# A change to a kernel

A Trainium2 kernel in Tile. Each change is traced through the code before it is run; then its result is given, and at the end why.

## The inputs

From the reference program:

~~~python
D_MODEL = 1024
BATCH = 1
SEQ = 256
DEPTH = 2
N_EVEN = (DEPTH + 1) // 2
N_ODD = DEPTH // 2
HEAD_DIM = 64
CONV_W = 3
A_W = D_MODEL // 2
B_W = D_MODEL - A_W
POOL_WINDOWS = (2, 4, 8, 16)
N_POOL = len(POOL_WINDOWS)
POOL_G = B_W // N_POOL
EV_IN_W = 3 * A_W + B_W
MIX_W = A_W + B_W
H_FOX = D_MODEL // (2 * HEAD_DIM)
H_MOBA = D_MODEL // (2 * HEAD_DIM)
H_ATT = H_FOX + H_MOBA
ATT_W = H_ATT * HEAD_DIM
OD_IN_W = 3 * ATT_W + H_FOX
ATTN_SCALE = HEAD_DIM ** -0.5
FOX_Q_BLOCK = 128
MOBA_BLOCK = 256
MOBA_TOPK = 3
MOBA_Q_CHUNK = 32
T5_BUCKETS = 32
T5_MAX_DIST = 128
FORGET_BIAS_INIT = 2.0
D_FF = 2816
RMS_EPS = 1e-6
DEPTH_2 = 1
N_SB_HEADS = 8
N_DIFF_HEADS = 4
N_DIFF_MAPS = 2 * N_DIFF_HEADS
SB_WIDTH = N_SB_HEADS * HEAD_DIM
DIFF_V_DIM = 2 * HEAD_DIM
DIFF_WIDTH = N_DIFF_HEADS * DIFF_V_DIM
DIFF_QK_WIDTH = N_DIFF_MAPS * HEAD_DIM
MIX_WIDTH = SB_WIDTH + DIFF_WIDTH
IN_PROJ_WIDTH = 3 * SB_WIDTH + 2 * DIFF_QK_WIDTH + DIFF_WIDTH
CONV_WIDTH = 3
PLE_DIM = 256
def setup_inputs(seed=0):
    out = dict(first_inputs(seed))
    for name, value in second_inputs(seed + 1).items():
        if name != "x":
            out[name + "_2"] = value
    return out
def setup_inputs(seed=0):
    import zlib
    import numpy as np
    out = dict(_drawn_inputs(seed))
    spreads = {}
    factors = {'ffn_conv_b': 5.917,
     'lambda_q1_2': 6.802,
     'lambda_k1_2': 5.757,
     'lambda_q2_2': 171.904,
     'g_subln_2': 2.678,
     'conv_b_2': 4.535,
     'g_ple_2': 24.791,
     'lambda_k2_2': 64.0}
    for name, (base, spread) in spreads.items():
        noise = np.random.default_rng([zlib.crc32(name.encode()), seed]).standard_normal(out[name].shape)
        drawn = base * np.exp(spread * noise) if base else spread * noise
        out[name] = jnp.asarray(drawn.astype(out[name].dtype))
    for name, factor in factors.items():
        out[name] = (out[name] * factor).astype(out[name].dtype)
    return out
~~~

## The kernel

This version passes the check below.

~~~python
import math
from contextlib import ExitStack
import numpy as np
import concourse.bass as bass
import concourse.tile as tile
from concourse import mybir
from concourse._compat import with_exitstack
F32 = mybir.dt.float32
F32R = mybir.dt.float32r
AF = mybir.ActivationFunctionType
OP = mybir.AluOpType
PSUM = bass.MemoryType.PSUM
DRAM = bass.MemoryType.DRAM
P = 128
S = 256
D = 1024
KC = D // P
D_FF = 2816
NJ = D_FF // P
EPS = 1e-6
BIG = 1e30
VB = 344
LAMBDA_INIT = 0.8 - 0.6 * math.exp(-0.3 * 0)
LAG = 2
TAIL = 3
AHEAD = 5
RAW_BUFS = 4
W_BUFS = 8
WAVE = 4
AFTER_FFN = [0, 2, 4, 6, 1, 3, 5, 7]
def ffn_order():
    steps = []
    held = NJ - TAIL - 2
    for j in range(NJ):
        steps.append(("in", j))
        if LAG <= j < held + LAG:
            steps.append(("out", j - LAG))
    return steps + [("out", j) for j in range(held, NJ)]
def unit_list():
    u = []
    def col(name, sel, c):
        u.append(("col", name, sel, c, 1024))
    def ffn(w_in, w_out, sel):
        for kind, j in ffn_order():
            if kind == "in":
                col(w_in, sel, j * P)
                col(w_in, sel, D_FF + j * P)
            else:
                u.append(("row", w_out, sel, j * P, 1024))
    for g in range(4):
        col("ev_w_in", 0, 1536 + g * P)
    for c in range(4):
        for s in (1, 2, 0):
            col("ev_w_in", 0, s * 512 + c * P)
    for n in range(KC):
        col("ev_w_out", 0, n * P)
    ffn("ffn_w_in", "ffn_w_out", 0)
    for b in (2, 0, 1):
        for k0, k1 in ((0, 3), (3, 6), (6, 8)):
            u.append(("vcol", "od_w_in", 0, (2048 + b * VB, VB, k0, k1), (k1 - k0) * VB))
    for i in range(8):
        col("od_w_in", 0, i * P)
        col("od_w_in", 0, 1024 + i * P)
    for n in range(KC):
        col("od_w_out", 0, n * P)
    ffn("ffn_w_in", "ffn_w_out", 1)
    for c0 in (2560, 1024):
        for k0 in range(0, KC, 2):
            u.append(("vcol", "w_in_2", 0, (c0, 512, k0, k0 + 2), 1024))
    for i in range(4):
        col("w_in_2", 0, 1536 + i * P)
        col("w_in_2", 0, 2048 + i * P)
    for i in range(4):
        col("w_in_2", 0, i * P)
        col("w_in_2", 0, 512 + i * P)
    for n in range(KC):
        col("w_o_2", 0, n * P)
    ffn("w_up_2", "w_down_2", 0)
    for n in range(KC):
        if n % 4 == 0:
            u.append(("proj", "w_ple_proj_2", 0, n, 1024))
        col("w_ple_gate_2", 0, n * P)
    return u
UNITS = unit_list()
def block_list():
    sizes = [1, 1, 1, 1]
    blocks, i = [], 0
    while i < len(UNITS):
        n = sizes[len(blocks)] if len(blocks) < len(sizes) else 2
        blocks.append(list(range(i, min(i + n, len(UNITS)))))
        i += n
    return blocks
BLOCKS = block_list()
def pack_weights(inp):
    out = np.empty(P * sum(u[4] for u in UNITS), np.float32)
    at = 0
    for blk in BLOCKS:
        parts = []
        for i in blk:
            kind, name, sel, c, n = UNITS[i]
            w = inp[name][sel]
            if kind == "col":
                a = w.reshape(KC, P, -1)[:, :, c:c + P].transpose(1, 0, 2)
            elif kind == "vcol":
                c0, wd, k0, k1 = c
                a = w.reshape(KC, P, -1)[k0:k1, :, c0:c0 + wd].transpose(1, 0, 2)
            elif kind == "row":
                a = w[c:c + P]
            else:
                a = w.reshape(2, P, KC, P)[:, :, c:c + 4].transpose(1, 2, 0, 3)
            parts.append(a.reshape(P, n))
        b = np.concatenate(parts, axis=1)
        out[at:at + b.size] = b.reshape(-1)
        at += b.size
    return out
SMALL = {}
def small_layout():
    at = 0
    for name, n in (("g_mix0", 8), ("evc", 12), ("pscale", 4), ("g_mix1", 8), ("g_ffn0", 8), ("g_ffn1", 8),
                    ("g_fin1", 8), ("g_attn2", 8), ("g_ffn2", 8), ("g_ple2", 8), ("g_fin2", 8),
                    ("cw0", 66), ("cb0", 22), ("cw1", 66), ("cb1", 22), ("cw2", 132), ("cb2", 44), ("gsub", 1),
                    ("bf", 8), ("lam", 256)):
        SMALL[name] = (at, n)
        at += n
    return at
N_SMALL = small_layout()
def pack_small(inp):
    out = np.empty((P, N_SMALL), np.float32)
    def put(name, a):
        at, n = SMALL[name]
        out[:, at:at + n] = a
    def vec(a):
        return a.reshape(-1, P).T
    def conv(a):
        return a.reshape(3, -1, P).transpose(2, 1, 0).reshape(P, -1)
    put("g_mix0", vec(inp["mix_norm_g"][0]))
    put("g_mix1", vec(inp["mix_norm_g"][1]))
    put("g_ffn0", vec(inp["ffn_norm_g"][0]))
    put("g_ffn1", vec(inp["ffn_norm_g"][1]))
    put("g_fin1", vec(inp["final_norm_g"]))
    put("g_attn2", vec(inp["g_attn_2"][0]))
    put("g_ffn2", vec(inp["g_ffn_2"][0]))
    put("g_ple2", vec(inp["g_ple_2"][0]))
    put("g_fin2", vec(inp["g_final_2"]))
    put("evc", conv(inp["ev_conv_w"][0]))
    put("pscale", vec(inp["ev_pool_scale"][0]))
    for l in range(2):
        put(f"cw{l}", conv(inp["ffn_conv_w"][l]))
        put(f"cb{l}", vec(inp["ffn_conv_b"][l]))
    put("cw2", conv(inp["conv_w_2"][0]))
    put("cb2", vec(inp["conv_b_2"][0]))
    put("gsub", vec(inp["g_subln_2"][0]))
    put("bf", inp["od_b_f"][0][None, :])
    put("lam", np.concatenate([inp[f"lambda_{n}_2"][0] for n in ("q1", "k1", "q2", "k2")])[None, :])
    return out
CONST = {}
def const_layout():
    at = 0
    for name, n in (("ident", 128), ("triu", 128), ("trin", 128), ("cmask", 256), ("smask", 384), ("icnt", 64)):
        CONST[name] = (at, n)
        at += n
    return at
N_CONST = const_layout()
def bucket(d):
    if d < 16:
        return max(d, 0)
    return min(16 + int(math.log(d / 16) / math.log(128 / 16) * 16), 31)
def pack_const():
    out = np.zeros((P, N_CONST), np.float32)
    def put(name, a):
        at, n = CONST[name]
        out[:, at:at + n] = a
    i, j = np.arange(P)[:, None], np.arange(P)[None, :]
    put("ident", (i == j))
    put("triu", (i <= j))
    put("trin", -(i > j).astype(np.float32))
    above = np.where(j <= i, 0.0, BIG)
    put("cmask", np.concatenate([np.zeros((P, P)), above], axis=1))
    past = np.where(i < j, 0.0, -BIG)
    put("smask", np.concatenate([past, np.zeros((P, P)), past], axis=1))
    ic = np.array([[1.0 / min(t + 1, w) for t in range(16)] for w in (2, 4, 8, 16)], np.float32)
    put("icnt", ic.reshape(1, 64))
    hot = np.zeros((40, 384), np.float32)
    for m in range(383):
        d = 255 - m
        if d >= 0:
            hot[bucket(d), m] = -1.0
        else:
            hot[32:40, m] = BIG
    return out, hot
@with_exitstack
def body(ctx: ExitStack, tc, x_t, p_t, wts, small, const, hot, poolw, rel, out):
    nc = tc.nc
    cp = ctx.enter_context(tc.tile_pool(name="consts", bufs=1))
    raw = ctx.enter_context(tc.tile_pool(name="raw", bufs=RAW_BUFS))
    wp = ctx.enter_context(tc.tile_pool(name="wp", bufs=W_BUFS))
    act = ctx.enter_context(tc.tile_pool(name="act", bufs=1))
    work = ctx.enter_context(tc.tile_pool(name="work", bufs=2))
    tiny = ctx.enter_context(tc.tile_pool(name="tiny", bufs=4))
    psum = ctx.enter_context(tc.tile_pool(name="psum", bufs=1, space=PSUM))
    dram = ctx.enter_context(tc.tile_pool(name="dram", bufs=1, space=DRAM))
    V, A, T, G = nc.vector, nc.scalar, nc.tensor, nc.gpsimd
    def mm_bank():
        return psum.tile([P, 512], F32, name="mm", bufs=3)
    def acc_bank():
        return psum.tile([P, 512], F32, name="acc", bufs=4)
    def pv_bank():
        return psum.tile([P, 512], F32, name="pv", bufs=1)
    def chunk_tile(name, bufs):
        return work.tile([P, 384], F32, name=name, bufs=bufs)
    def l_tile():
        return chunk_tile("L", 4)
    def e_tile():
        return chunk_tile("E", 4)
    def m_tile():
        return chunk_tile("fm", 2)
    def y_tile():
        return work.tile([P, S], F32, name="fy", bufs=2)
    def pair_tile():
        return work.tile([P, 2, S], F32, name="ug", bufs=3)
    def halves(bank):
        return bank.rearrange("p (a s) -> p a s", a=2)
    A.preload_act_table(AF.Silu)
    h = act.tile([P, KC, S], F32, name="h")
    sm = cp.tile([P, N_SMALL], F32, name="sm")
    cn = cp.tile([P, N_CONST], F32, name="cn")
    hotb = cp.tile([32, 384], F32, name="hotb")
    hotm = cp.tile([8, 384], F32, name="hotm")
    relt = cp.tile([32, 16], F32, name="relt")
    poolt = cp.tile([P, 4 * P], F32, name="poolt")
    g0 = cp.tile([P, 8], F32, name="g0")
    nc.sync.dma_start(g0, small[:, 0:8])
    nc.sync.dma_start(h[:, 0:4], x_t[:, 0:4])
    def late_loads(stage):
        if stage == 0:
            nc.sync.dma_start(h[:, 4:8], x_t[:, 4:8])
        elif stage == 1:
            nc.scalar.dma_start(sm, small)
            nc.scalar.dma_start(cn, const)
            nc.scalar.dma_start(poolt, poolw)
        else:
            nc.scalar.dma_start(hotb, hot[0:32])
            nc.scalar.dma_start(hotm, hot[32:40])
            nc.scalar.dma_start(relt, rel)
    def sv(name, i=None):
        at, m = SMALL[name]
        return sm[:, at:at + m] if i is None else sm[:, at + i:at + i + 1]
    def cv(name):
        at, m = CONST[name]
        return cn[:, at:at + m]
    ident = cv("ident")
    ones = cp.tile([P, P], F32, name="ones")
    V.memset(ones, 1.0)
    nones = cp.tile([P, P], F32, name="nones")
    V.memset(nones, -1.0)
    mh = cp.tile([P, 2], F32, name="mh")
    G.memset(mh, -0.5)
    state = {"unit": 0, "split": 0, "blk": 0, "at": 0}
    rawt, split = {}, {}
    block_of = {i: b for b, blk in enumerate(BLOCKS) for i in blk}
    def load_block():
        b = state["blk"]
        n = sum(UNITS[i][4] for i in BLOCKS[b])
        t = raw.tile([P, 2 * 1032], F32, name="raw")
        cuts = (0, 512, n) if b == 0 else (0, n)
        for c0, c1 in zip(cuts, cuts[1:]):
            nc.sync.dma_start(t[:, c0:c1], bass.AP(tensor=wts.tensor, offset=wts.offset + state["at"] + c0,
                                                   ap=[[n, P], [1, c1 - c0]]))
        if b == 0:
            late_loads(0)
        elif b == 2:
            late_loads(1)
        at = 0
        for i in BLOCKS[b]:
            rawt[i] = t[:, at:at + UNITS[i][4]]
            at += UNITS[i][4]
        state["at"] += P * n
        state["blk"] += 1
    def split_unit():
        i = state["split"]
        while state["blk"] <= min(block_of[i] + RAW_BUFS - 1, len(BLOCKS) - 1):
            load_block()
        state["split"] += 1
        n = UNITS[i][4]
        r = rawt.pop(i)
        hi = wp.tile([P, 1032], F32R, name="whi")
        lo = wp.tile([P, 1032], F32R, name="wlo")
        cuts = (0, 512, n) if i < 2 else (0, n)
        for c0, c1 in zip(cuts, cuts[1:]):
            A.copy(hi[:, c0:c1], r[:, c0:c1])
            V.tensor_tensor(lo[:, c0:c1], r[:, c0:c1], hi[:, c0:c1].bitcast(F32), op=OP.subtract)
        split[i] = (hi, lo)
    def take(kind, name):
        i = state["unit"]
        assert UNITS[i][0] == kind and UNITS[i][1] == name, (UNITS[i], kind, name)
        state["unit"] += 1
        while state["split"] <= min(i + AHEAD, len(UNITS) - 1):
            split_unit()
        return split.pop(i)
    started = {}
    def mm3(ps, bank, ahi, alo, bhi, blo, last=False):
        for n, (a, b) in enumerate(((ahi, bhi), (ahi, blo), (alo, bhi))):
            first = id(bank) not in started
            started[id(bank)] = bank
            T.matmul(ps, a, b, start=first, stop=last and n == 2, skip_group_check=True)
    xhi = act.tile([P, KC, S], F32R, name="xhi")
    xlo = act.tile([P, KC, S], F32R, name="xlo")
    yhi = act.tile([P, KC, S], F32R, name="yhi")
    ylo = act.tile([P, KC, S], F32R, name="ylo")
    def put_x(c, g):
        A.activation(xhi[:, c], h[:, c], AF.Copy, scale=g[:, c:c + 1])
        V.scalar_tensor_tensor(xlo[:, c], h[:, c], g[:, c:c + 1], xhi[:, c].bitcast(F32), op0=OP.mult,
                               op1=OP.subtract)
    def put_y(c, src, tiles=None):
        a, b = tiles or (yhi[:, c], ylo[:, c])
        A.copy(a, src)
        V.tensor_tensor(b, src, a.bitcast(F32), op=OP.subtract)
    def square_sum(chunks, scale=None):
        s = work.tile([P, S], F32, name="ssum")
        for i, c in enumerate(chunks):
            q = s if i == 0 else work.tile([P, S], F32, name="sq")
            if scale is None:
                A.activation(q, h[:, c], AF.Square)
            else:
                A.activation(q, h[:, c], AF.Square, scale=scale[:, c:c + 1])
            if i:
                V.tensor_tensor(s, s, q, op=OP.add)
        return s
    def mean_cols(sums, size, eps=EPS):
        pn = pv_bank()
        for t in range(2):
            for i, s in enumerate(sums):
                T.matmul(pn[:, 2 * t:2 * t + 2], s[:, t * P:(t + 1) * P], ones[:, 0:2], start=i == 0,
                         stop=i == len(sums) - 1)
        m = tiny.tile([P, 2], F32, name="mcol")
        V.tensor_scalar(m, pn[:, 0:4:2], 1.0 / size, eps, op0=OP.mult, op1=OP.add)
        return m
    def rsqrt_cols(m):
        r = tiny.tile([P, 2], F32, name="rcol")
        G.tensor_tensor(r, m, mh, op=OP.pow)
        return r
    def rows_of(r, dst, neg=None):
        pr = pv_bank()
        for t in range(2):
            T.matmul(pr[:, t * P:(t + 1) * P], r[:, t:t + 1].to_broadcast([P, P]), ident, start=True, stop=True)
        if neg is not None:
            A.activation(neg, pr[:, :S], AF.Copy, scale=-0.125)
        A.copy(dst, pr[:, :S])
    def norm_cols(chunks):
        return rsqrt_cols(mean_cols([square_sum(chunks)], D))
    def row_tile():
        return work.tile([P, 2, S], F32, name="rrow", bufs=2)
    def project(name, n, bank, order=range(KC), by_unit=False):
        ws = [take("col", name) for _ in range(n)]
        last = order[-1]
        todo = [(k, i) for i in range(n) for k in order] if by_unit else [(k, i) for k in order for i in range(n)]
        for k, i in todo:
            hi, lo = ws[i]
            mm3(bank[:, i * S:(i + 1) * S], bank, hi[:, k * P:(k + 1) * P], lo[:, k * P:(k + 1) * P],
                xhi[:, k], xlo[:, k], last=k == last)
    def shifted(dst, src, w, b=None):
        if b is None:
            A.activation(dst, src, AF.Copy, scale=w[:, 2:3])
        else:
            A.activation(dst, src, AF.Identity, scale=w[:, 2:3], bias=b)
        V.scalar_tensor_tensor(dst[:, 1:], src[:, :S - 1], w[:, 1:2], dst[:, 1:], op0=OP.mult, op1=OP.add)
        V.scalar_tensor_tensor(dst[:, 2:], src[:, :S - 2], w[:, 0:1], dst[:, 2:], op0=OP.mult, op1=OP.add)
    def finish(n, ps, g):
        V.tensor_tensor(h[:, n], ps, h[:, n], op=OP.add)
        if g is not None:
            put_x(n, g)
    class OutProject:
        def __init__(self, name, g, order):
            self.name, self.g, self.order = name, g, order
            self.banks, self.ws, self.at = None, None, 0
        def piece(self):
            if self.banks is None:
                self.banks = [mm_bank() for _ in range(WAVE // 2)]
                self.ws = [take("col", self.name) for _ in range(WAVE)]
            k = self.order[self.at]
            self.at += 1
            for n in range(WAVE):
                hi, lo = self.ws[n]
                b = self.banks[n // 2]
                mm3(b[:, (n % 2) * S:(n % 2 + 1) * S], b, hi[:, k * P:(k + 1) * P], lo[:, k * P:(k + 1) * P],
                    yhi[:, k], ylo[:, k], last=self.at == KC)
        def rest(self):
            while self.at < KC:
                self.piece()
            for n in range(WAVE):
                finish(n, self.banks[n // 2][:, (n % 2) * S:(n % 2 + 1) * S], self.g)
            for n in range(WAVE, KC):
                b = acc_bank()
                hi, lo = take("col", self.name)
                for k in range(KC):
                    mm3(b[:, :S], b, hi[:, k * P:(k + 1) * P], lo[:, k * P:(k + 1) * P], yhi[:, k], ylo[:, k],
                        last=k == KC - 1)
                finish(n, b[:, :S], self.g)
    def ffn(l, w_in, w_out, order, g, after_first=None):
        two = l == 2
        rr = row_tile()
        accs = [acc_bank() for _ in range(4)]
        banks, tail, r = {}, [], None
        def elementwise(j):
            bank = banks.pop(j)
            ug = pair_tile()
            V.tensor_tensor(ug, halves(bank), rr[:, 1:2].to_broadcast([P, 2, S]), op=OP.mult)
            a = l_tile()[:, :S]
            cw = sv(f"cw{l}")
            shifted(a, ug[:, 0], cw[:, 3 * j:3 * j + 3], sv(f"cb{l}", j))
            val = ug[:, 1]
            if two:
                val = e_tile()[:, :S]
                shifted(val, ug[:, 1], cw[:, 3 * (NJ + j):3 * (NJ + j) + 3], sv(f"cb{l}", NJ + j))
            z = m_tile()[:, :S]
            A.activation(z, a, AF.Gelu_apprx_tanh if two else AF.Silu)
            y = y_tile()
            V.tensor_tensor(y, z, val, op=OP.mult)
            put_y(j % KC, y)
        def product(j, w, n, last):
            bank = accs[n // 2]
            hi, lo = w
            mm3(bank[:, (n % 2) * S:(n % 2 + 1) * S], bank, hi[:, n * P:(n + 1) * P], lo[:, n * P:(n + 1) * P],
                yhi[:, j % KC], ylo[:, j % KC], last=last)
        for kind, j in ffn_order():
            if kind == "in":
                banks[j] = mm_bank()
                project(w_in, 2, banks[j], order=order)
                if j == 0:
                    r = norm_cols(order)
                    if after_first:
                        after_first()
                    continue
                if j == 1:
                    rows_of(r, rr[:, 1])
                    elementwise(0)
                elementwise(j)
            else:
                w = take("row", w_out)
                if j < NJ - TAIL:
                    for n in range(KC):
                        product(j, w, n, False)
                else:
                    tail.append((j, w))
        for n in AFTER_FFN:
            for j, w in tail:
                product(j, w, n, j == NJ - 1)
            finish(n, accs[n // 2][:, (n % 2) * S:(n % 2 + 1) * S], g)
    load_block()
    for c in range(KC):
        put_x(c, g0)
    rr = row_tile()
    banks = []
    for i in range(2):
        b = mm_bank()
        project("ev_w_in", 2, b, by_unit=i == 0)
        banks.append(b)
        if i == 0:
            r = norm_cols(range(KC))
        else:
            rows_of(r, rr[:, 1])
            late_loads(2)
    pooled = []
    def pool_inputs(g2):
        u2 = pair_tile()
        V.tensor_tensor(u2, halves(banks[g2]), rr[:, 1:2].to_broadcast([P, 2, S]), op=OP.mult)
        for i in range(2):
            gi = 2 * g2 + i
            w = 2 << gi
            u = cur = u2[:, i]
            step = 1
            while step < w:
                nxt = l_tile()[:, :S]
                A.copy(nxt[:, :step], cur[:, :step])
                V.tensor_tensor(nxt[:, step:], cur[:, step:], cur[:, :S - step], op=OP.add)
                cur = nxt
                step *= 2
            pp = chunk_tile("pt", 4)[:, :S]
            V.tensor_tensor(pp[:, :16], cur[:, :16], cv("icnt")[:, 16 * gi:16 * gi + 16], op=OP.mult)
            V.tensor_tensor(pp[:, :16], pp[:, :16], u[:, :16], op=OP.subtract)
            V.scalar_tensor_tensor(pp[:, 16:], cur[:, 16:], 1.0 / w, u[:, 16:], op0=OP.mult, op1=OP.subtract)
            pooled.append(pp)
    def pool_outputs(gi):
        pb = pv_bank()
        T.matmul(pb[:, :S], poolt[:, gi * P:(gi + 1) * P], pooled[gi], start=True, stop=True)
        y = y_tile()
        V.tensor_scalar(y, pb[:, :S], sv("pscale", gi), None, op0=OP.mult)
        put_y(4 + gi, y)
    def gated(c, b1, b2):
        cvt = pair_tile()
        V.tensor_tensor(cvt, halves(b1), rr[:, 1:2].to_broadcast([P, 2, S]), op=OP.mult)
        pr = m_tile()[:, :S]
        V.tensor_tensor(pr, cvt[:, 0], cvt[:, 1], op=OP.mult)
        a = l_tile()[:, :S]
        shifted(a, pr, sv("evc")[:, 3 * c:3 * c + 3])
        gb = e_tile()[:, :S]
        V.tensor_tensor(gb, b2[:, :S], rr[:, 1], op=OP.mult)
        y = y_tile()
        V.tensor_tensor(y, gb, a, op=OP.mult)
        put_y(c, y)
    pool_inputs(0)
    for c in range(4):
        b1, b2 = mm_bank(), acc_bank()
        project("ev_w_in", 2, b1)
        project("ev_w_in", 1, b2)
        if c == 0:
            pool_inputs(1)
        gated(c, b1, b2)
        if c >= 1:
            for gi in ((0, 1), (2, 3), ())[c - 1]:
                pool_outputs(gi)
    tables = dram.tile([2, 8, P, 384], F32, name="tables")
    for i in range(2):
        pb = pv_bank()
        T.matmul(pb[:8, :384], relt[:, 8 * i:8 * i + 8], hotb, start=True, stop=True)
        tb = work.tile([8, 384], F32, name="tb", bufs=1)
        V.tensor_tensor(tb, pb[:8, :384], hotm, op=OP.add)
        nc.scalar.dma_start(tables[i], tb[:, None, :].to_broadcast([8, P, 384]))
    def window_tile():
        return act.tile([P, 2, S], F32, name="win", bufs=3)
    def window(i, c):
        t = window_tile()
        src = tables[i, 2 * c]
        nc.scalar.dma_start(t, bass.AP(tensor=src.tensor, offset=src.offset + 127,
                                       ap=[[383, P], [384 * P, 2], [1, S]]))
        return t
    OutProject("ev_w_out", sv("g_ffn0"), [4, 5, 6, 7, 0, 1, 2, 3]).rest()
    ffn(0, "ffn_w_in", "ffn_w_out", list(range(KC)), sv("g_mix1"))
    def values(name, blocks, width, units, order, after):
        for b in range(blocks):
            banks = [mm_bank() if b % 2 == 0 else acc_bank() for _ in range(2)]
            for k0, k1 in units:
                hi, lo = take("vcol", name)
                for k in range(k0, k1):
                    o = (k - k0) * width
                    for t in range(2):
                        mm3(banks[t][:, :width], banks[t], xhi[:, order[k], t * P:(t + 1) * P],
                            xlo[:, order[k], t * P:(t + 1) * P], hi[:, o:o + width], lo[:, o:o + width],
                            last=k == KC - 1)
            after(b, banks)
    class Chunk:
        due = (5, 12, 14)
        due_last = (5, 10, 13)
        def __init__(self, i, name, rr, v):
            self.i, self.name, self.rr, self.v = i, name, rr, v
        def half(self, i):
            if i == 0:
                self.bank = mm_bank()
            hi, lo = take("col", self.name)
            for k in range(KC):
                mm3(self.bank[:, i * S:(i + 1) * S], self.bank, hi[:, k * P:(k + 1) * P], lo[:, k * P:(k + 1) * P],
                    xhi[:, k], xlo[:, k], last=k == KC - 1)
            if i == 1:
                self.qk = pair_tile()
                V.tensor_tensor(self.qk, halves(self.bank), self.rr, op=OP.mult)
    def attend(chunks, out_project):
        n = len(chunks)
        todo = []
        for c, ch in enumerate(chunks):
            for s, d in enumerate(ch.due_last if c == n - 1 else ch.due):
                todo.append((4 * c + d, c, s))
        todo.sort()
        t, nxt = 0, 0
        while todo:
            if nxt < 2 * n:
                chunks[nxt // 2].half(nxt % 2)
                nxt += 1
                t += 2
            else:
                if out_project.at < KC - 1:
                    out_project.piece()
                t += 1
            while todo and todo[0][0] <= t:
                _, c, s = todo.pop(0)
                chunks[c].steps[s]()
        out_project.rest()
    def logits(qk):
        pss = [acc_bank(), acc_bank()]
        for c0, c1, n in ((0, 128, 128), (128, 384, 256)):
            for a in range(2):
                sl = slice(64 * a, 64 * a + 64)
                T.matmul(pss[a][:, c0:c1], qk[sl, 0, c0:c0 + 128], qk[sl, 1, 0:n], start=True, stop=True)
        return pss
    def exps(ps, b0, b1):
        L = l_tile()
        mn = tiny.tile([P, 2], F32, name="mn", bufs=6)
        V.tensor_tensor_reduce(L[:, 0:128], ps[:, 0:128], b0, 1.0, 3e38, OP.add, OP.min, mn[:, 0:1])
        V.tensor_tensor_reduce(L[:, 128:384], ps[:, 128:384], b1, 1.0, 3e38, OP.add, OP.min, mn[:, 1:2])
        E = e_tile()
        den = tiny.tile([P, 2], F32, name="den", bufs=6)
        A.activation(E[:, 0:128], L[:, 0:128], AF.Exp, bias=mn[:, 0:1], scale=-1.0, accum_out=den[:, 0:1])
        A.activation(E[:, 128:384], L[:, 128:384], AF.Exp, bias=mn[:, 1:2], scale=-1.0, accum_out=den[:, 1:2])
        rd = tiny.tile([P, 2], F32, name="rd", bufs=6)
        V.reciprocal(rd, den)
        return E, rd
    def normalise(E, rd):
        V.tensor_scalar(E[:, 0:128], E[:, 0:128], rd[:, 0:1], None, op0=OP.mult)
        V.tensor_scalar(E[:, 128:384], E[:, 128:384], rd[:, 1:2], None, op0=OP.mult)
        return E
    def transposed(E):
        pt = acc_bank()
        for i in range(3):
            T.transpose(pt[:, i * P:(i + 1) * P], E[:, i * P:(i + 1) * P], ident)
        w = chunk_tile("pt", 4)
        A.copy(w, pt[:, :384])
        return w
    def weigh(pb, ws, v, c0, n):
        for cs, ks, t in (((0, 256), (0, 256), 0), ((128, 256), (256, 384), 1)):
            for a, w in enumerate(ws):
                T.matmul(pb[n * a:n * a + n, cs[0]:cs[1]], v[:, t, c0 + n * a:c0 + n * a + n], w[:, ks[0]:ks[1]],
                         start=t == 0, stop=t == 1, skip_group_check=True)
    v1 = act.tile([P, 2, D], F32, name="v")
    zf = tiny.tile([P, 2, 8], F32, name="zf", bufs=1)
    lf = tiny.tile([P, 2, 8], F32, name="lf", bufs=1)
    fq = tiny.tile([P, 2, 8], F32, name="fq", bufs=1)
    fscr = dram.tile([8, S], F32, name="fscr")
    rr = row_tile()
    got = {}
    def forget_rates():
        e = tiny.tile([P, 2, 8], F32, name="lfe", bufs=1)
        V.scalar_tensor_tensor(e, zf, -1.0, zf, op0=OP.mult, op1=OP.min)
        A.activation(e, e, AF.Exp)
        A.activation(e, e, AF.Ln, bias=1.0)
        V.scalar_tensor_tensor(lf, zf, 0.0, e, op0=OP.min, op1=OP.subtract)
    def forget_sums():
        triu = cv("triu")
        pb = pv_bank()
        T.matmul(pb[:8, 0:128], lf[:, 0], triu, start=True, stop=True)
        T.matmul(pb[:8, 128:256], lf[:, 1], triu, start=True, stop=False, skip_group_check=True)
        T.matmul(pb[:8, 128:256], lf[:, 0], ones, start=False, stop=True, skip_group_check=True)
        fr = work.tile([8, S], F32, name="tb", bufs=1)
        V.tensor_copy(fr, pb[:8, :256])
        nc.scalar.dma_start(fscr, fr)
        pc = pv_bank()
        T.matmul(pc[:, 0:8], triu, lf[:, 0], start=True, stop=True)
        T.matmul(pc[:, 8:16], triu, lf[:, 1], start=True, stop=False, skip_group_check=True)
        T.matmul(pc[:, 8:16], ones, lf[:, 0], start=False, stop=True, skip_group_check=True)
        V.tensor_copy(fq, pc[:, 0:16].rearrange("p (a s) -> p a s", a=2))
    def forget_rows(c):
        t = window_tile()
        src = fscr[2 * c]
        nc.scalar.dma_start(t, bass.AP(tensor=src.tensor, offset=src.offset, ap=[[0, P], [1, 2 * S]]))
        return t
    def after_values1(b, banks):
        at, n = ((2 * VB, D - 2 * VB), (0, VB), (VB, VB))[b]
        if b == 0:
            A.preload_act_table_set("natural_log_exp_and_others")
            got["r"] = norm_cols(AFTER_FFN)
        r = got["r"]
        for t in range(2):
            if b == 0:
                V.scalar_tensor_tensor(zf[:, t], banks[t][:, n:n + 8], r[:, t:t + 1], sv("bf"), op0=OP.mult,
                                       op1=OP.add)
            A.activation(v1[:, t, at:at + n], banks[t][:, :n], AF.Copy, scale=r[:, t:t + 1])
        if b == 0:
            forget_rates()
        elif b == 1:
            rows_of(r, rr[:, 1], rr[:, 0])
            forget_sums()
    values("od_w_in", 3, VB, ((0, 3), (3, 6), (6, 8)), list(range(KC)), after_values1)
    class Soft(Chunk):
        def __init__(self, *args):
            super().__init__(*args)
            self.steps = (self.scores, self.turn, self.mix)
            self.b = forget_rows(self.i) if self.i < 2 else None
        def scores(self):
            b = self.b or (forget_rows(self.i) if self.i < 4 else window(0, self.i - 4))
            self.E = []
            for a, ps in enumerate(logits(self.qk)):
                if self.i < 4:
                    hd = 2 * self.i + a
                    fm = m_tile()
                    cm = cv("cmask")
                    V.scalar_tensor_tensor(fm[:, 0:128], b[:, a, 0:128], fq[:, 0, hd:hd + 1], cm[:, 128:256],
                                           op0=OP.subtract, op1=OP.add)
                    V.scalar_tensor_tensor(fm[:, 128:384], b[:, a], fq[:, 1, hd:hd + 1], cm, op0=OP.subtract,
                                           op1=OP.add)
                    b0, b1 = fm[:, 0:128], fm[:, 128:384]
                else:
                    b0, b1 = b[:, a, 128:256], b[:, a]
                self.E.append(normalise(*exps(ps, b0, b1)))
        def turn(self):
            self.w = [transposed(E) for E in self.E]
        def mix(self):
            pb = pv_bank()
            weigh(pb, self.w, self.v, 2 * self.i * 64, 64)
            put_y(self.i, pb[:, :S])
    attend([Soft(i, "od_w_in", rr, v1) for i in range(8)], OutProject("od_w_out", sv("g_ffn1"), list(range(KC))))
    gfa = cp.tile([P, 8], F32, name="gfa")
    gs8 = cp.tile([P, 1], F32, name="gs8")
    nlam = cp.tile([P, 1], F32, name="nlam")
    def make_lambda():
        V.tensor_tensor(gfa, sv("g_fin1"), sv("g_attn2"), op=OP.mult)
        V.tensor_scalar(gs8, sv("gsub"), 1.0 - LAMBDA_INIT, None, op0=OP.mult)
        lm = sv("lam")
        ls = tiny.tile([P, 2], F32, name="ls", bufs=1)
        for i in range(2):
            lj = tiny.tile([P, 64], F32, name="lj", bufs=1)
            V.tensor_tensor(lj, lm[:, 128 * i:128 * i + 64], lm[:, 128 * i + 64:128 * i + 128], op=OP.mult)
            V.tensor_reduce(ls[:, i:i + 1], lj, mybir.AxisListType.X, OP.add)
        A.activation(ls, ls, AF.Exp)
        V.tensor_tensor(nlam, ls[:, 1:2], ls[:, 0:1], op=OP.subtract)
        V.tensor_scalar(nlam, nlam, LAMBDA_INIT, None, op0=OP.subtract)
    make_lambda()
    ffn(1, "ffn_w_in", "ffn_w_out", list(range(KC)), gfa)
    rr = row_tile()
    r1w = work.tile([P, S], F32, name="r1w", bufs=1)
    v2 = act.tile([P, 2, D], F32, name="v")
    def after_values2(b, banks):
        if b == 0:
            A.preload_act_table_set("natural_log_exp_and_others")
            r1 = norm_cols(AFTER_FFN)
            m2 = mean_cols([square_sum(AFTER_FFN, sv("g_fin1"))], D, 0.0)
            q1 = tiny.tile([P, 2], F32, name="q1")
            V.tensor_tensor(q1, r1, r1, op=OP.mult)
            V.tensor_tensor(q1, q1, m2, op=OP.mult)
            V.tensor_scalar(q1, q1, EPS, None, op0=OP.add)
            r12 = tiny.tile([P, 2], F32, name="r12")
            V.tensor_tensor(r12, r1, rsqrt_cols(q1), op=OP.mult)
            got["r"], got["r1"] = r12, r1
        r = got["r"]
        at = 512 * (1 - b)
        for t in range(2):
            A.activation(v2[:, t, at:at + 512], banks[t], AF.Copy, scale=r[:, t:t + 1])
        if b == 1:
            rows_of(r, rr[:, 1], rr[:, 0])
    values("w_in_2", 2, 512, tuple((k, k + 2) for k in range(0, KC, 2)), list(range(KC)), after_values2)
    class Diff(Chunk):
        due = (5, 12, 14, 16, 18)
        def __init__(self, *args):
            super().__init__(*args)
            self.steps = (self.scores, self.turn, self.mix, self.norm, self.scale)
        def scores(self):
            if self.i == 0:
                rows_of(got["r1"], r1w)
            w = window(1, self.i)
            (E0, d0), (E1, d1) = [exps(ps, w[:, a, 128:256], w[:, a]) for a, ps in enumerate(logits(self.qk))]
            V.tensor_scalar(d1, d1, nlam, None, op0=OP.mult)
            normalise(E0, d0)
            for sl, t in ((slice(0, 128), 0), (slice(128, 384), 1)):
                V.scalar_tensor_tensor(E0[:, sl], E1[:, sl], d1[:, t:t + 1], E0[:, sl], op0=OP.mult, op1=OP.add)
            self.E = E0
        def turn(self):
            self.w = transposed(self.E)
        def mix(self):
            pb = pv_bank()
            weigh(pb, [self.w], self.v, 512 + self.i * P, P)
            self.o = y_tile()
            V.tensor_copy(self.o, pb[:, :S])
            self.q = work.tile([P, S], F32, name="sq")
            A.activation(self.q, self.o, AF.Square)
        def norm(self):
            self.r = rsqrt_cols(mean_cols([self.q], P))
        def scale(self):
            rw = m_tile()[:, :S]
            rows_of(self.r, rw)
            V.scalar_tensor_tensor(self.o, self.o, gs8, rw, op0=OP.mult, op1=OP.mult)
            put_y(4 + self.i, self.o)
            for c in (2 * self.i, 2 * self.i + 1):
                V.scalar_tensor_tensor(h[:, c], h[:, c], sv("g_fin1", c), r1w, op0=OP.mult, op1=OP.mult)
    class Stick(Chunk):
        def __init__(self, *args):
            super().__init__(*args)
            self.steps = (self.scores, self.between, self.mix)
        def scores(self):
            self.lb, self.nl = [], []
            pss = [acc_bank(), acc_bank()]
            for s in range(2):
                for a in range(2):
                    sl = slice(64 * a, 64 * a + 64)
                    q, k = self.qk[sl, 0], self.qk[sl, 1]
                    if s == 0:
                        T.matmul(pss[a][:, 0:256], k[:, 0:128], q, start=True, stop=True)
                    else:
                        T.matmul(pss[a][:, 256:384], k[:, 128:256], q[:, 128:256], start=True, stop=True)
            for ps in pss:
                z = l_tile()
                V.scalar_tensor_tensor(z, ps[:, :384], -1.0, cv("smask"), op0=OP.mult, op1=OP.add)
                e = m_tile()
                V.scalar_tensor_tensor(e, z, -1.0, z, op0=OP.mult, op1=OP.min)
                A.activation(e, e, AF.Exp)
                A.activation(e, e, AF.Ln, bias=1.0)
                lb = e_tile()
                V.scalar_tensor_tensor(lb, z, 0.0, e, op0=OP.min, op1=OP.subtract)
                V.scalar_tensor_tensor(z, z, 0.0, e, op0=OP.max, op1=OP.add)
                self.lb.append(lb)
                self.nl.append(z)
        def between(self):
            self.w = []
            trin = cv("trin")
            for lb, nl in zip(self.lb, self.nl):
                ps = acc_bank()
                T.matmul(ps[:, 0:256], trin, nl[:, 0:256], start=True, stop=False, skip_group_check=True)
                T.matmul(ps[:, 128:256], nones, nl[:, 256:384], start=False, stop=True, skip_group_check=True)
                T.matmul(ps[:, 256:384], trin, nl[:, 256:384], start=False, stop=True, skip_group_check=True)
                V.tensor_tensor(lb, ps[:, :384], lb, op=OP.add)
                w = chunk_tile("pt", 4)
                A.activation(w, lb, AF.Exp)
                self.w.append(w)
        def mix(self):
            pb = pv_bank()
            weigh(pb, self.w, self.v, 2 * self.i * 64, 64)
            put_y(self.i, pb[:, :S])
    attend([Diff(i, "w_in_2", rr, v2) for i in range(4)] + [Stick(i, "w_in_2", rr, v2) for i in range(4)],
           OutProject("w_o_2", sv("g_ffn2"), [4, 5, 6, 7, 0, 1, 2, 3]))
    ph = act.tile([P, 4, S], F32R, name="v")
    phi, plo = ph[:, 0:2], ph[:, 2:4]
    def load_p():
        t = window_tile()
        nc.scalar.dma_start(t, p_t)
        for k in range(2):
            put_y(k, t[:, k], (phi[:, k], plo[:, k]))
    ffn(2, "w_up_2", "w_down_2", list(range(KC)), sv("g_ple2"), load_p)
    rr = row_tile()
    res = act.tile([P, 2, D], F32, tag="yhi")
    outs = [acc_bank() for _ in range(4)]
    banks = {}
    pw, r, s7 = None, None, None
    def gate(n):
        bank = banks.pop(n)
        z = l_tile()[:, :S]
        V.tensor_tensor(z, bank[:, :S], rr[:, 1], op=OP.mult)
        A.activation(z, z, AF.Sigmoid)
        V.tensor_tensor(z, bank[:, S:], z, op=OP.mult)
        finish(n, z, None)
    def turned(n):
        hg = y_tile()
        V.tensor_scalar(hg, h[:, n], sv("g_fin2", n), None, op0=OP.mult)
        for t in range(2):
            T.transpose(outs[2 * t + n // 4][:, (n % 4) * P:(n % 4 + 1) * P], hg[:, t * P:(t + 1) * P], ident)
    for n in range(KC):
        if n % 4 == 0:
            pw = take("proj", "w_ple_proj_2")
        banks[n] = bank = mm_bank()
        for k in range(2):
            o = ((n % 4) * 2 + k) * P
            mm3(bank[:, S:2 * S], bank, pw[0][:, o:o + P], pw[1][:, o:o + P], phi[:, k], plo[:, k], last=k == 1)
        project("w_ple_gate_2", 1, bank, order=AFTER_FFN if n == 0 else range(KC))
        if n == 0:
            r = norm_cols(AFTER_FFN)
            continue
        if n == 2:
            rows_of(r, rr[:, 1])
            gate(0)
            gate(1)
        if n >= 2:
            gate(n)
        if n >= 4:
            turned(n - 4)
    for n in range(4, 7):
        turned(n)
    s = square_sum(range(7))
    q = work.tile([P, S], F32, name="sq")
    A.activation(q, h[:, 7], AF.Square)
    turned(7)
    r = rsqrt_cols(mean_cols([s, q], D))
    for b in range(2):
        for t in range(2):
            dst = res[:, t, 512 * b:512 * b + 512]
            if t == 0:
                A.activation(dst, outs[2 * t + b], AF.Copy, scale=r[:, t:t + 1])
            else:
                V.tensor_scalar(dst, outs[2 * t + b], r[:, t:t + 1], None, op0=OP.mult)
            nc.sync.dma_start(out[t * P:(t + 1) * P, 512 * b:512 * b + 512], dst)
def kernel(**inputs):
    import concourse.bacc as _bacc
    from concourse.bass_utils import run_bass_kernel_spmd as _run
    inp = {k: np.asarray(v) for k, v in inputs.items()}
    c, hot = pack_const()
    arrays = {
        "x_t": np.ascontiguousarray(inp["x"][0].T.reshape(KC, P, S).transpose(1, 0, 2)),
        "p_t": np.ascontiguousarray(inp["p_2"][0, 0].T.reshape(2, P, S).transpose(1, 0, 2)),
        "wts": pack_weights(inp),
        "small": pack_small(inp),
        "const": c,
        "hot": hot,
        "poolw": np.ascontiguousarray(inp["ev_pool_w"][0].transpose(1, 0, 2).reshape(P, 4 * P)),
        "rel": np.ascontiguousarray(np.concatenate([inp["rel_bias"], inp["rel_bias_2"]], axis=1)),
    }
    nc = _bacc.Bacc("TRN2", target_bir_lowering=False, num_devices=1)
    args = [nc.dram_tensor(f"in_{k}_dram", a.shape, mybir.dt.from_np(a.dtype), kind="ExternalInput").ap()
            for k, a in arrays.items()]
    args.append(nc.dram_tensor("out_0_dram", (S, D), F32, kind="ExternalOutput").ap())
    with tile.TileContext(nc) as tc:
        body(tc, *args)
    r = _run(nc, [{f"in_{k}_dram": a for k, a in arrays.items()}], core_ids=[0])
    return np.asarray(r.results[0]["out_0_dram"]).reshape(1, S, D)
~~~

## The check

Each version is built for the chip and then run in the instruction-level simulator with its race detector on. The run must end, and the outputs must be finite and agree with the reference within bounds. A version can fail by a data race, a semaphore race, a deadlock, NaN or inf, wrong values, a read of memory that it has not written, or a refusal by the build. The simulator fills memory that was never written with NaN and refuses most reads of bytes that still belong to an earlier tile. Tile gives a tile its slot at its first write; tiles of one tag take their slots in the order in which the code first writes them, while other ready work may be reordered; a deadlock over slots is found when the kernel is built. The race detector takes semaphore waits and drains, with what follows from them, as order. Queue order serves between TensorE's matmuls and transposes, except in the row-tile case below; on another engine it does not order a compute instruction's write after an earlier compute instruction's read, whatever the distance. It also counts as data races, when nothing orders them, two engines on one PSUM bank and 32-partition quadrant, reads included; two matmuls from different row tiles of one tiling mode into one bank and quadrant; and two Pool instructions in which different Q7 cores both read or both write the same 16 partitions, the cores being counted from each operand's start partition. A wait on an engine's compute instruction covers its earlier compute instructions. Most reads of SBUF or PSUM bytes last written under another tensor's name are refused, padding included.

## Change 1, to the kernel above

~~~diff
--- before.py
+++ after.py
@@ -199,6 +199,7 @@
     tiny = ctx.enter_context(tc.tile_pool(name="tiny", bufs=4))
     psum = ctx.enter_context(tc.tile_pool(name="psum", bufs=1, space=PSUM))
     dram = ctx.enter_context(tc.tile_pool(name="dram", bufs=1, space=DRAM))
+    ctx.enter_context(tc.manual_schedule())
     V, A, T, G = nc.vector, nc.scalar, nc.tensor, nc.gpsimd
     def mm_bank():
         return psum.tile([P, 512], F32, name="mm", bufs=3)
@@ -255,7 +256,7 @@
     V.memset(nones, -1.0)
     mh = cp.tile([P, 2], F32, name="mh")
     G.memset(mh, -0.5)
-    state = {"unit": 0, "split": 0, "blk": 0, "at": 0}
+    state = {"unit": 0, "split": 0, "blk": 0, "at": 0, "held": None}
     rawt, split = {}, {}
     block_of = {i: b for b, blk in enumerate(BLOCKS) for i in blk}
     def load_block():
@@ -294,9 +295,15 @@
         i = state["unit"]
         assert UNITS[i][0] == kind and UNITS[i][1] == name, (UNITS[i], kind, name)
         state["unit"] += 1
-        while state["split"] <= min(i + AHEAD, len(UNITS) - 1):
+        first = i if state["held"] is None else state["held"]
+        while state["split"] <= min(i + AHEAD, first + W_BUFS - 1, len(UNITS) - 1):
             split_unit()
         return split.pop(i)
+    def take_group(kind, name, n, held=None):
+        state["held"] = state["unit"] if held is None else held
+        ws = [take(kind, name) for _ in range(n)]
+        state["held"] = None
+        return ws
     started = {}
     def mm3(ps, bank, ahi, alo, bhi, blo, last=False):
         for n, (a, b) in enumerate(((ahi, bhi), (ahi, blo), (alo, bhi))):
@@ -350,8 +357,8 @@
         return rsqrt_cols(mean_cols([square_sum(chunks)], D))
     def row_tile():
         return work.tile([P, 2, S], F32, name="rrow", bufs=2)
-    def project(name, n, bank, order=range(KC), by_unit=False):
-        ws = [take("col", name) for _ in range(n)]
+    def project(name, n, bank, order=range(KC), by_unit=False, held=None):
+        ws = take_group("col", name, n, held)
         last = order[-1]
         todo = [(k, i) for i in range(n) for k in order] if by_unit else [(k, i) for k in order for i in range(n)]
         for k, i in todo:
@@ -376,7 +383,7 @@
         def piece(self):
             if self.banks is None:
                 self.banks = [mm_bank() for _ in range(WAVE // 2)]
-                self.ws = [take("col", self.name) for _ in range(WAVE)]
+                self.ws = take_group("col", self.name, WAVE)
             k = self.order[self.at]
             self.at += 1
             for n in range(WAVE):
@@ -436,12 +443,12 @@
                     elementwise(0)
                 elementwise(j)
             else:
-                w = take("row", w_out)
                 if j < NJ - TAIL:
+                    w = take("row", w_out)
                     for n in range(KC):
                         product(j, w, n, False)
-                else:
-                    tail.append((j, w))
+                elif not tail:
+                    tail = list(zip(range(j, NJ), take_group("row", w_out, TAIL)))
         for n in AFTER_FFN:
             for j, w in tail:
                 product(j, w, n, j == NJ - 1)
@@ -831,11 +838,12 @@
     for n in range(KC):
         if n % 4 == 0:
             pw = take("proj", "w_ple_proj_2")
+            held = state["unit"] - 1
         banks[n] = bank = mm_bank()
         for k in range(2):
             o = ((n % 4) * 2 + k) * P
             mm3(bank[:, S:2 * S], bank, pw[0][:, o:o + P], pw[1][:, o:o + P], phi[:, k], plo[:, k], last=k == 1)
-        project("w_ple_gate_2", 1, bank, order=AFTER_FFN if n == 0 else range(KC))
+        project("w_ple_gate_2", 1, bank, order=AFTER_FFN if n == 0 else range(KC), held=held)
         if n == 0:
             r = norm_cols(AFTER_FFN)
             continue
~~~

### Trace

1. The hunks in order.
   - `ctx.enter_context(tc.manual_schedule())` is entered after all pools. It touches the issue order of every later instruction, and so every slot reuse.
   - `state` gains `"held": None`.
   - `take` caps its split loop at `first + W_BUFS - 1`; new `take_group` sets `held`. Tags `whi`, `wlo` (8 slots) and `raw` (4).
   - `project` takes its units through `take_group`, with an optional `held`.
   - `OutProject.piece` takes its 4 units through `take_group`.
   - The `ffn` tail takes its 3 `row` units in one group at the first tail step.
   - The last loop records `held` as the `proj` unit's index and hands it to `project`.

2. What does the manual schedule demand? Its body is not printed. Its name, and a change that bounds look-ahead by slot count, point to instructions staying in the order of the code. The requirement is then as follows: for each tag of N slots, the first write of tile k+N must come in the code after the last access of tile k. Otherwise an instruction waits for a later one and the build finds a deadlock. The scheduler could previously move other ready work ahead of a waiting split on its engine; that freedom is now gone.

3. `whi`/`wlo`, plain case. `take(i)` outside a group has `first = i` and splits to min(i+5, i+7) = i+5. Unit i+5 reuses the slot of i-3. `values`, `half` and non-tail `row` steps emit their matmuls right after each take, so i-3 is finished. A pair in `project` ends with split first+6, reusing first-2, which is also finished.

4. `WAVE` group. Units f to f+3 are taken before any matmul. Uncapped, `take(f+3)` would split f+8, which needs the slot of f, whose matmuls come later. The cap gives min(f+8, f+7) = f+7, reusing f-1. Is f-1 finished at the first `piece`? In `attend`, `piece` is reached only when `nxt < 2 * n` is false, so all halves are emitted. `rest` then finishes all eight `piece` calls before `take` of f+4, which splits to f+9, reusing f and f+1. Both are read by then.

5. `ffn` tail. `held = 22 - 3 - 2 = 17`; steps "out" 0 to 16 are interleaved and 17 to 21 come at the end. Steps 17 and 18 satisfy `j < NJ - TAIL` (19) and take singly. At j = 19 `tail` is empty, so three units are taken and zipped with `range(19, 22)`; 20 and 21 do nothing. The last take splits to first+7, reusing first-1 (unit of j = 18), whose products are emitted. Unit order and names still match `unit_list`, so the assert holds. `yhi` chunks for 17 to 21 are 1 to 5, all distinct.

6. Last loop. With `proj` at p, gates are p+1 to p+4. `take("proj")` splits to p+5. The gates use `first = p`, hence caps p+6, p+7, p+7, p+7, and the slot of p stays untouched through n = 3. At n = 4 the next `proj` is p+5 and splits to p+9, the last unit, reusing p and p+1; `pw`'s last matmul and that gate are already emitted. Can the cap starve `split.pop(i)`? The largest i - first is 4, below 7, so every taken unit has been split.

7. `raw`. Splitting unit i in block b loads up to b+3, which reuses block b-1. Every unit of b-1 precedes i and has its `A.copy` and subtract emitted. The initial `load_block()` plus `split_unit` of unit 0 load blocks 0 to 3. `late_loads(1)` fires there at b == 2, before the first `sv`.

8. PSUM `mm`, 3 slots. At the start two banks are held; `pool_inputs(0)` reads the first before the loop, c = 0 takes the third, and `pool_inputs(1)` reads the second before c = 1 writes a fourth. In `ffn`, banks 0 and 1 are both consumed at j = 1. In the last loop banks 0, 1, 2 are live together, and gates 0, 1, 2 all run at n = 2 before n = 3 writes. `OutProject` needs two while no `half` is pending.

9. `acc`, 4 slots. `accs` in `ffn` are first written at "out" 0, after all earlier ones were read; `outs` likewise from `turned(0)` on, after `finish` read the `accs`. `logits` writes two that `exps` reads in the same step. `transposed` and `between` read theirs at once. The two row tiles in `logits` go to `pss[0]` and `pss[1]`, different banks, and any reuse follows a VectorE read. The Trainium skill's PSUM page says colliding row tiles in one bank and quadrant are an error; no such pair is brought together.

10. `pv`, 1 slot. Each user (`mean_cols`, `rows_of`, `pool_outputs`, the `tables` loop, `forget_sums`, `mix`) emits its reads before the next `pv_bank` is written. In `forget_sums`, `pb` is copied to `fr` before `pc` is written.

11. Do long-lived `attend` tiles fit? E tiles: two per chunk from 4c+5 to 4c+12. Chunk c+2 writes at 4c+13, after `turn` of c in the sorted `todo`, so four suffice. `Stick` holds two L tiles over the same span, also four. `pt`: two per chunk from 4c+12 to 4c+14, next chunk at 4c+16. At the end, (38, 6, mix) sorts before (38, 7, turn). `qk` in `ug`: written by t = 4c+4, read at 4c+5, three slots.

12. `Diff` holds `self.o` (`fy`, 2) from 4c+14 to 4c+18, and `self.q` (`sq`, 2) to 4c+16; the next chunk's `mix` is at 4c+18 and sorts after `scale` of c. `win` has two live from the constructors plus one, and each is read in its own `scores`. `fm` is used at once.

13. Single-slot and long tags. `v` passes v1, v2, `ph` in sequence, with v1's last `weigh` before `after_values2` and v2's before `load_p`. `res` under `yhi` is written after the last `ffn(2)` product. `tb` is read by its DMA before the next write. `rcol` (4): `r1` is read at `Diff` chunk 0, after only one further allocation. `rrow` (2) always sees the older one finished.

14. Values. No matmul's operands change. The `started` flags follow code order in each bank, and with one `start` per bank the second half overwrites cleared bits, the rule the skill's PSUM page gives for groups in disjoint columns. SBUF sizes do not change.

15. Weighing. The riskiest point is the four-unit hold in `piece` with eight weight slots, closed by `min(i + AHEAD, first + W_BUFS - 1, len(UNITS) - 1)`; next is `pw`, closed by `held=held`. No tag needs a slot released by later code. What remains is the unprinted `manual_schedule`, where a deadlock would be the likeliest fault. The forecast is that the version passes.

Verdict before the run: it passes the check (chance of passing: 83 in 100).

### Result

The version passed the check.

## Why change 1 passed

A near version deadlocked:

~~~text
DeadlockException: Deadlock detected!
Tile whi_4462 (needed by I-4464, InstTensorCopy from kernel.py::291) is waiting for a slot of tag 'whi' (without tag= or offset=, a tile's tag is its name) of pool 'wp' (bufs=8); all of that tag's slots are held by whi_4178, whi_4223, whi_4290, whi_4335, whi_4402, whi_4448, whi_4452, whi_4458.
Tile raw_4652 (needed by I-4653, InstDMACopy from kernel.py::268) is waiting for a slot of tag 'raw' (without tag= or offset=, a tile's tag is its name) of pool 'raw' (bufs=4); all of that tag's slots are held by raw_4221, raw_4333, raw_4446, raw_4456.
[cut]
~~~

From that version to this one (the hunks that bear on the fault; 3 others are left out):

~~~diff
--- before.py
+++ after.py
@@ -257,5 +257,5 @@
     mh = cp.tile([P, 2], F32, name="mh")
     G.memset(mh, -0.5)
-    state = {"unit": 0, "split": 0, "blk": 0, "at": 0}
+    state = {"unit": 0, "split": 0, "blk": 0, "at": 0, "held": None}
     rawt, split = {}, {}
     block_of = {i: b for b, blk in enumerate(BLOCKS) for i in blk}
@@ -296,7 +296,13 @@
         assert UNITS[i][0] == kind and UNITS[i][1] == name, (UNITS[i], kind, name)
         state["unit"] += 1
-        while state["split"] <= min(i + AHEAD, len(UNITS) - 1):
+        first = i if state["held"] is None else state["held"]
+        while state["split"] <= min(i + AHEAD, first + W_BUFS - 1, len(UNITS) - 1):
             split_unit()
         return split.pop(i)
+    def take_group(kind, name, n, held=None):
+        state["held"] = state["unit"] if held is None else held
+        ws = [take(kind, name) for _ in range(n)]
+        state["held"] = None
+        return ws
     started = {}
     def mm3(ps, bank, ahi, alo, bhi, blo, last=False):
@@ -378,5 +384,5 @@
             if self.banks is None:
                 self.banks = [mm_bank() for _ in range(WAVE // 2)]
-                self.ws = [take("col", self.name) for _ in range(WAVE)]
+                self.ws = take_group("col", self.name, WAVE)
             k = self.order[self.at]
             self.at += 1
~~~

The riskiest place is `OutProject.piece`, which takes `WAVE` = 4 units f to f+3 before any of their matmuls. Without a cap, the fourth take splits up to (f+3)+`AHEAD` = f+8, and with `W_BUFS` = 8 that unit needs f's slot.

The near version's message fits this. Eight `whi` tiles are held and a ninth, `whi_4462`, waits at `A.copy`. The held tiles are 45, 67, 45, 67 and 46 ids apart, then 4 and 6, then 4 to the ninth. That matches one split per `half` in `attend`, then four back-to-back takes, so the place is likely `od_w_out`, the first group taken inside an `attend`; the message does not name it.

There f's slot is freed only after the `piece` for the last k. Those matmuls need `yhi` chunks that later `put_y` calls write with `A.copy` on ScalarE, behind the waiting copy. The `raw_4652` wait likely follows from it.

`min(i + AHEAD, first + W_BUFS - 1, len(UNITS) - 1)`, with `first` held at f by `take_group`, stops at f+7, whose slot belonged to the finished f-1. The deciding rule is eight slots per tag, from the code and the message; that order stays as written under `manual_schedule` is inferred.

On a chip. No chip run of this version is shown, and a pass in the simulator leaves that open.

The trace in hindsight. The forecast was right. Step 4 decided it: the uncapped f+8 against the capped f+7 is the pair of units the near version's message fits.

Step 2 is a guess about unprinted behaviour, and its "first write of tile k+N must come in the code after the last access of tile k" is likely too strict. The near version's `ev_w_out` group breaks it too, yet the ids do not fit that group: a gap there would span two units' 48 matmuls, and the first gap is 45. At `ev_w_out` every `put_y` is already issued, so an order kept per engine would not block.

The pass settles that doubt for this version only.

When a kernel is put under a manual schedule, check each group of tiles taken together before use: look-ahead counted from the group's last member must not reach the slot of its first where that slot's release depends on work queued later on the engine that waits.
